# A change to a kernel

A Trainium2 kernel in raw Bass. Each change is traced through the code before it is run; then its result is given, and at the end why.

## The inputs

From the reference program:

~~~python
D_MODEL = 1024
BATCH = 1
SEQ = 1024
DEPTH = 1
DEC_BATCH = 8
DEC_SEQ = 8
PAST_LEN = 1024
PAGE_SIZE = 128
N_META = 16
EPS = 1e-6
ROPE_THETA = 10000.0
MLA_HEADS = 8
Q_LORA = 256
KV_LORA = 128
NOPE_DIM = 64
ROPE_DIM = 32
V_DIM = 64
MLA_SCALE = 1.0 / math.sqrt(NOPE_DIM + ROPE_DIM)
Q_BLOCK = 128
RET_HEADS = 8
RET_DK = 64
RET_DV = 64
RET_CHUNK = 128
MIX_WIDTH = MLA_HEADS * V_DIM + RET_HEADS * RET_DV
IN_WIDTH = Q_LORA + KV_LORA + ROPE_DIM + 3 * RET_HEADS * RET_DK + RET_HEADS * RET_DV
PEER_HEADS = 8
N_KEYS = 128
N_EXPERTS = N_KEYS * N_KEYS
PEER_KEY_DIM = 128
PEER_TOPK = 16
PEER_BLOCK = 128
kernel_name = 'hymba_mla_retention_peer_step'
_drawn_inputs = setup_inputs
def setup_inputs(seed: int = 0) -> dict:
    key = jax.random.key(seed)
    ks = jax.random.split(key, 24)
    n_pages = PAST_LEN // PAGE_SIZE
    n_used = DEC_BATCH * n_pages
    n_pool = (n_used * 5) // 4
    nrm = lambda k, shp, sc: jax.random.normal(k, shp, jnp.float32) * sc
    gain = lambda k, n: 1.0 + 0.02 * jax.random.normal(k, (DEPTH, n), jnp.float32)
    page_table = jax.random.permutation(ks[5], n_pool)[:n_used].astype(jnp.int32).reshape(DEC_BATCH, n_pages)
    return {
        'x_prompt': nrm(ks[0], (BATCH, SEQ, D_MODEL), 1.0),
        'x_sample': nrm(ks[1], (DEC_BATCH, DEC_SEQ, D_MODEL), 1.0),
        'cache_ckv': nrm(ks[2], (DEPTH, n_pool, PAGE_SIZE, KV_LORA), 1.0),
        'cache_krope': nrm(ks[3], (DEPTH, n_pool, PAGE_SIZE, ROPE_DIM), 1.0),
        'state_ret': nrm(ks[4], (DEPTH, DEC_BATCH, RET_HEADS, RET_DK, RET_DV), 0.1),
        'page_table': page_table,
        'meta_tokens': nrm(ks[6], (N_META, D_MODEL), 1.0),
        'g_mix': gain(ks[7], D_MODEL),
        'w_in': nrm(ks[8], (DEPTH, D_MODEL, IN_WIDTH), D_MODEL ** -0.5),
        'g_q': gain(ks[9], Q_LORA),
        'w_uq': nrm(ks[10], (DEPTH, Q_LORA, MLA_HEADS, NOPE_DIM + ROPE_DIM), Q_LORA ** -0.5),
        'g_kv': gain(ks[11], KV_LORA),
        'w_uk': nrm(ks[12], (DEPTH, KV_LORA, MLA_HEADS, NOPE_DIM), KV_LORA ** -0.5),
        'w_uv': nrm(ks[13], (DEPTH, KV_LORA, MLA_HEADS, V_DIM), KV_LORA ** -0.5),
        'w_out': nrm(ks[14], (DEPTH, MIX_WIDTH, D_MODEL), MIX_WIDTH ** -0.5),
        'g_ffn': gain(ks[15], D_MODEL),
        'w_query': nrm(ks[16], (DEPTH, D_MODEL, PEER_HEADS * PEER_KEY_DIM), D_MODEL ** -0.5),
        'sub_keys': nrm(ks[17], (DEPTH, PEER_HEADS, 2, N_KEYS, PEER_KEY_DIM // 2), (PEER_KEY_DIM // 2) ** -0.5),
        'u_experts': nrm(ks[18], (DEPTH, N_EXPERTS, D_MODEL), D_MODEL ** -0.5),
        'v_experts': nrm(ks[19], (DEPTH, N_EXPERTS, D_MODEL), 0.5),
        'g_final': 1.0 + 0.02 * jax.random.normal(ks[20], (D_MODEL,), jnp.float32),
    }
def setup_inputs(seed=0):
    import zlib
    import numpy as np
    out = dict(_drawn_inputs(seed))
    spreads = {}
    factors = {'g_q': 5.784, 'g_final': 2.935}
    for name, (base, spread) in spreads.items():
        noise = np.random.default_rng([zlib.crc32(name.encode()), seed]).standard_normal(out[name].shape)
        drawn = base * np.exp(spread * noise) if base else spread * noise
        out[name] = __import__('jax').numpy.asarray(drawn.astype(out[name].dtype))
    for name, factor in factors.items():
        out[name] = (out[name] * factor).astype(out[name].dtype)
    return out
~~~

## The kernel

This version passes the check below. Parts that the changes do not touch are left out, as marked.

~~~python
from contextlib import ExitStack
import numpy as np
import concourse.bass as bass
from concourse import mybir
F32 = mybir.dt.float32
BF16 = mybir.dt.bfloat16
U32 = mybir.dt.uint32
U16 = mybir.dt.uint16
I32 = mybir.dt.int32
ACT = mybir.ActivationFunctionType
ALU = mybir.AluOpType
AX = mybir.AxisListType.X
P = 128
D = 1024
NCH = D // P
# ... lines 16 to 29 left out
TOPK = 16
# ... lines 31 to 33 left out
RN = 8
AUX = 2 * RN
NR = AUX + 7
# ... lines 37 to 45 left out
ITEMS = [
    [(0, 1), (1, 1), (1, 0)] + [(c, t) for c in range(2, NWC) for t in (1, 0) if t or c in KEPT] +
    [(0, 0), (0, 2), (1, 2), (2, 0), (2, 2)] + [(c, t) for c in range(3, NWC) for t in (0, 2) if t or c not in KEPT]]
ITEMS += [[(c, t) for c in range(NWC) for t in q] for q in PASSES[1:]]
PARKED = {}
for _n, _q in enumerate(ITEMS):
    for _c, _t in _q:
        if _t != 1 and not (_t == 0 and _c in KEPT):
            PARKED[_c, _t] = len(PARKED)
# ... lines 55 to 61 stand in the diff
def last_slot(t):
    return P * t - 1 if t <= NTILE else NSLOT - 1
def stage(st, t):
    n = len(ITEMS[t]) + 1 if st == "items" else PARTS[st]
    return [(st, t, k) for k in range(n)]
def mixed(a, b):
    out, j = [], 0
    for i, x in enumerate(a):
        out.append(x)
        while j * len(a) < (i + 1) * len(b):
            out.append(b[j])
            j += 1
    return out + b[j:]
def pieces(t):
    return 4 if t == 1 else 2
def plan():
    turns = [[] for _ in range(NSLOT + LAG + 4)]
    def spread(items, lo, hi):
        for i, x in enumerate(items):
# ... lines 81 to 95 stand in the diff
    spread(stage("items", 1), 26, 160)
    spread(prep(2), 190, 208)
    spread(stage("items", 2), 208, 4 * P + 28)
    for t in range(1, NTILE):
# ... lines 100 to 106 stand in the diff
        if t + 2 <= NTILE:
            spread(stage("lda", t + 2), at + 64, at + 65)
            spread(stage("kv", t + 2) + stage("q", t + 2), at + 96, at + 128)
    at = P * (NTILE - 2)
    spread(stage("lds", SMP), at + 62, at + 100)
    spread(stage("kv", SMP) + stage("q", SMP), at + 92, at + 104)
    spread(stage("atts", SMP) + stage("rets", SMP), at + 104, at + 182)
    at += P
    spread(top(NTILE, 1), at, at + 40)
    spread(tail(SMP), at + 54, at + 78)
    spread(top(SMP, 0) + top(SMP, 1), at + 78, at + 118)
    return first, turns
# ... lines 119 to 121 left out
    def to(self, k):
        while self.now < k:
            yield
def build(nc, A, marks):
    new_marks, totals = {}, {}
    ctx = ExitStack()
    with ctx:
        def sb(name, shape, dt=F32):
            return ctx.enter_context(nc.sbuf_tensor(name, shape, dt))
# ... lines 131 to 133 left out
        keysT = sb("keysT", [P, H, P])
# ... lines 135 to 151 left out
        T1 = sb("T1", [P, D])
        B1 = sb("B1", [P, D])
        PP = sb("PP", [P, 1152])
        scr = sb("scr", [P, 1152])
# ... lines 156 to 162 left out
        SC = sb("SC", [P, 2 * D])
# ... lines 164 to 185 left out
        R = sb("R", [P, NR, D])
        PS = ctx.enter_context(nc.psum_tensor("PS", [P, 8 * 512], F32))
        prd = nc.dram_tensor("prd", (SMP * P, IN_W), F32).ap()
        def bank(b, lo=0, hi=512):
            return PS[:, 512 * b + lo:512 * b + hi]
        Y = PS[:, 0:1024]
        two = lambda b: PS[:, 512 * b:512 * b + 1024]
# ... lines 193 to 198 left out
        gq = gcol[:, NCH:NCH + 2]
# ... lines 200 to 202 left out
        sst = R[:, AUX:AUX + 2, :].rearrange("p a (b c e) -> p (a b) c e", b=4, c=4)
        cachev = [R[:, AUX + 2, :], R[:, AUX + 3, :]]
        kcT = R[:, AUX + 4, :]
        kdb = R[:, AUX + 4, :]
        krcT = R[0:ROPE, AUX + 5, :]
        krc = [R[:, AUX + 6, 0:256], R[:, AUX + 6, 256:512]]
        latS = R[:, AUX + 6, 512:1024]
        pgt = stg[0:1, 0, 0:DEC_B * PAGES].bitcast(I32)
        def gffn_half(n):
# ... lines 212 to 219 stand in the diff
        def ckv_of(t):
            return ckvS[:] if t else best[:].rearrange("p h k -> p (h k)")
        def kr_of(t):
# ... lines 223 to 228 left out
        X_IN = {1: xb[:, 1, :], 0: SC[:, 0:D], 2: xb[:, 0, :]}
        X_N = {1: xb[:, 0, :], 0: SC[:, 0:D], 2: SC[:, D:2 * D]}
        X_T = {1: hb[:, 0, :], 0: R[:, 21, :], 2: R[:, 20, :]}
        def p_in(n, j):
            return R[:, AUX + 3 + j, :] if n else X_IN[PASSES[0][j]]
        def p_xn(n, j):
            return R[:, AUX + 3 + j, :] if n else X_N[PASSES[0][j]]
        def p_xT(n, j):
            return R[:, AUX + j, :] if n else X_T[PASSES[0][j]]
        def p_cols(c):
            return WCH * c, min(WCH * c + WCH, IN_W)
        def p_chunk(n, c):
            i = AUX + 3 + 2 * (c % 2) if n else 2 * c
            lo, hi = p_cols(c)
            return R[:, i:i + 2, :].rearrange("p a d -> p (a d)")[:, 0:NCH * (hi - lo)].rearrange("p (c n) -> p c n", c=NCH)
        def w_rows(c):
            lo, hi = p_cols(c)
            return A["t_win"][:, NCH * lo:NCH * hi].rearrange("p (c n) -> p c n", c=NCH)
        def p_turn(n, j, f):
            return bank(4) if n or j == 2 else bank(2 * j + f)
        def p_bank(n, i):
            return bank(4) if n else bank(i % 2)
        def w_bufs(t):
# ... lines 252 to 257 stand in the diff
             "trg0", "trg1", "ld_id", "early", "const", "ld_w", "kv_out", "ckvr", "y0", "y1", "st_in", "st_out", "late",
             "pg", "cv0", "cv1"]
        S = {n: ctx.enter_context(nc.semaphore(n + "_done" if n in ("dve", "act", "pe", "pool") else n)) for n in names}
        dve_done, act_done, pe_done, pool_done = S["dve"], S["act"], S["pe"], S["pool"]
# ... lines 262 to 264 left out
            def count(self, name=None, s=None, by=1):
                s = s or self.own
                totals[s] = totals.get(s, 0) + by
                if name is not None:
                    assert (s, name) not in new_marks, (s, name)
                    new_marks[(s, name)] = totals[s]
                return by
            def at(self, s, name):
                assert not marks or (s, name) in marks, (s, name)
                return marks.get((s, name), 1)
# ... lines 275 to 277 left out
        def run(steps, peer):
            live = {}
            def go(items):
                for st, t, k in items:
                    if st not in steps:
                        continue
                    if k == 0:
                        p = Part()
                        live[st, t] = (p, steps[st](p, t))
                    p, gen = live[st, t]
                    p.now = k
                    next(gen, None)
                    if k == len(stage(st, t)) - 1:
                        p.now = 10 ** 6
                        for _ in gen:
                            raise AssertionError((st, t))
            go(FIRST)
            for g, items in enumerate(TURNS):
                go(items)
                if peer is not None:
                    peer(g)
        block = ctx.enter_context(nc.Block())
        @block.sync
        def _(e):
            c = Counter("sp")
            def dma(out, in_, s, name):
                e.dma_start(out, in_).then_inc(S[s], c.count(name, s, 16))
# ... lines 305 to 331 left out
            def prep(p, nj):
# ... lines 333 to 337 left out
                if n:
                    if j == 0:
                        e.wait_ge(pe_done, c.at("pe", f"P{n - 1}_{len(ITEMS[n - 1]) - 1}"))
                    t = PASSES[n][j]
                    dma(p_in(n, j), x_rows[P * (t - 1):P * t, :], f"px{j}", f"x{n}_{j}")
            def items(p, n):
# ... lines 344 to 365 left out
            def kv(p, t):
                yield from p.to(2)
                e.wait_ge(dve_done, c.at("dve", f"kv{t}"))
# ... lines 369 to 385 left out
            def lda(p, t):
                yield from p.to(0)
                e.wait_ge(dve_done, c.at("dve", f"ret{t - 1}"))
# ... lines 389 to 393 left out
            def parked(t, k):
                if t == SMP and k in KEPT:
                    e.wait_ge(S["pr0st"], c.at("pr0st", "pr0"))
                else:
                    e.wait_ge(S[f"ps{PARKED[k, t % SMP] % 2}"], c.at(f"ps{PARKED[k, t % SMP] % 2}", f"{t % SMP}_{k}"))
            def ldb(p, t):
# ... lines 400 to 404 left out
            def lds(p, t):
                yield from lda(p, t)
                yield from ldb(p, t)
                e.wait_ge(pe_done, c.at("pe", f"P2_{len(ITEMS[2]) - 1}"))
# ... lines 409 to 416 left out
                e.wait_ge(dve_done, c.at("dve", f"nb{NTILE}_{H - 1}"))
                dma(mask16[:], A["c_new"], "late", "all")
                for k in range(2):
                    at = len(PARKED) - 1 - k
                    e.wait_ge(S[f"ps{at % 2}"], c.at(f"ps{at % 2}", f"{INTO[at][1]}_{INTO[at][0]}"))
                dma(pgt, A["page_table"].rearrange("(o b) g -> o (b g)", o=1), "pg", "pages")
                for b in range(2):
                    for f in range(4):
                        yield from p.to(19 + 4 * b + f)
                        if b == 0 and f == 0:
                            e.wait_ge(S["pg"], c.at("pg", "pages"))
# ... lines 428 to 438 left out
            def atts(p, t):
# ... lines 440 to 443 left out
            def rets(p, t):
# ... lines 445 to 450 left out
            def load_w(t, m, p):
                nb = w_bufs(t)
                which = "o" if m < NCH else "q"
                if m >= nb:
                    j = m - nb
                    at = f"used {'o' if j < NCH else 'q'}{t}_{j % NCH}"
                    e.wait_ge(pe_done, c.at("pe", at))
                elif t == 1:
                    e.wait_ge(pe_done, c.at("pe", f"P0_{ITEMS[0].index((1, 2))}"))
                elif t == 2:
                    e.wait_ge(S["pr0st"], c.at("pr0st", "pr0"))
                    e.wait_ge(pe_done, c.at("pe", "meta su"))
                else:
                    e.wait_ge(pe_done, c.at("pe", f"used q{t - 1}_{NCH - 1}"))
                w = A["w_out" if which == "o" else "w_query"].rearrange("o k n -> (o k) n")
                k = m % NCH
                dma(w_buf(t, m), w[k * P:(k + 1) * P, :], f"w{m % nb}", f"{which}{t}_{k}")
            def out(p, t):
                nb = w_bufs(t)
# ... lines 470 to 478 stand in the diff
                    yield from p.to(1 + m - nb - NCH)
                    load_w(t, m, p)
            def peer(g):
# ... lines 482 to 496 left out
            def load_x(t):
                if t > 2:
                    e.wait_ge(S[f"y{t % 2}"], c.at(f"y{t % 2}", f"y{t - 2}"))
                if t == SMP:
                    dma(xb[0:NSMP, t % 2, :], A["x_sample"].rearrange("b t d -> (b t) d"), f"xb{t % 2}", f"a{t}")
# ... lines 502 to 508 stand in the diff
        def _(e):
            c = Counter("pool")
            e.memset(SC[:, 0:D], 0.0).then_inc(pool_done, c.count("x cleared"))
# ... lines 512 to 516 left out
            def gather(dst, table, index, s, name):
                e.indirect_dma_start(dst, None, table, bass.IndirectOffsetOnAxis(ap=index, axis=0)).then_inc(
                    S[s], c.count(name, s, 16))
            def index(s):
                t = tile_of(s)
                return idxS[:, s - P * NTILE:s - P * NTILE + 1] if t == SMP else idx[:, t % 2, s % P:s % P + 1]
            def peer(s):
# ... lines 524 to 533 stand in the diff
                    e.wait_ge(dve_done, c.at("dve", "idxS"))
                elif t < SMP and s % P % (P // pieces(t)) == 0:
                    e.wait_ge(dve_done, c.at("dve", f"top{t}_{s % P * pieces(t) // P}"))
                gather(pair(s), A["t_uv"], index(s), f"uv{s % RN}", f"u{s}")
            run({}, peer)
        @block.tensor
        def _(e):
            c = Counter("pe")
            mm = e.matmul
            def transposes(src, n, dst, rows=P):
                for k in range(n):
                    m = e.transpose(dst(k), src(k), ident[0:rows, 0:rows])
                return m
            def prep(p, nj):
                n, j = nj // 4, nj % 4
                for f in range(2):
                    yield from p.to(2 + 2 * f)
                    if f == 0:
                        e.wait_ge(dve_done, c.at("dve", f"xn{n}_{j}"))
                        if n == 0 and j == 0:
                            e.wait_ge(S["ld_id"], c.at("ld_id", "gq"))
                        if n and j == 0:
                            e.wait_ge(act_done, c.at("act", f"P{n - 1}_{len(ITEMS[n - 1]) - 1}"))
# ... lines 557 to 562 left out
            def items(p, n):
                for i, (k, t) in enumerate(ITEMS[n]):
# ... lines 565 to 568 left out
                    e.wait_ge(S[wc], c.at(wc, f"P{n}_{k}"))
# ... lines 570 to 575 left out
                    for q in range(NCH):
                        m = mm(p_bank(n, i)[:, 0:hi - lo], p_xT(n, j)[:, P * q:P * q + P], w[:, q, :],
                               start=q == 0, stop=q == NCH - 1)
                    m.then_inc(pe_done, c.count(f"P{n}_{i}"))
            def kv(p, t):
                yield from p.to(3)
                e.wait_ge(dve_done, c.at("dve", f"kv{t}"))
# ... lines 583 to 589 stand in the diff
                    e.wait_ge(act_done, c.at("act", f"cqn{t}"))
                    e.transpose(bank(5, 2 * P, 3 * P), B1[:, 0:P], ident[:])
                    m = e.transpose(bank(5, 3 * P, 4 * P), B1[:, P:2 * P], ident[:])
                m.then_inc(pe_done, c.count(f"kvT{t}"))
            def meta(p, t):
                yield from p.to(2)
                e.wait_ge(dve_done, c.at("dve", "meta kd"))
                e.wait_ge(act_done, c.at("act", "kvT0"))
                for q in range(4):
                    m = mm(bank(5, P * q, P * q + P), ckvT[:, 144 + P * q:272 + P * q],
                           source(0, C_RV + P * q, C_RV + P * q + P), start=True, stop=True)
                m.then_inc(pe_done, c.count("meta su"))
            def q(p, t):
                yield from p.to(0)
                e.wait_ge(act_done, c.at("act", f"kvT{t}"))
                if t == 1:
                    e.wait_ge(S["ld_w"], c.at("ld_w", "w"))
                for n in range(2):
                    for k in range(2):
                        m = mm(bank(2 + n, 0, 384), T1[:, P * k:P * k + P], w_uq[:, k, 384 * n:384 * n + 384],
# ... lines 610 to 626 left out
            def att(p, t):
# ... lines 628 to 640 left out
                for h in range(H):
                    yield from p.to(4 * h)
                    if h == 0:
                        e.wait_ge(act_done, c.at("act", f"qlat{t}"))
                        e.wait_ge(S["ckvr"], c.at("ckvr", f"{t}"))
                    else:
                        e.wait_ge(dve_done, c.at("dve", f"nb{t}_{h - 1}"))
# ... lines 648 to 651 left out
                    m.then_inc(pe_done, c.count(f"S{t}_{h}"))
# ... lines 653 to 687 left out
            def ret(p, t):
# ... lines 689 to 705 left out
            def atts(p, t):
# ... lines 707 to 713 left out
                for b in range(DEC_B):
# ... lines 715 to 717 left out
                    else:
                        e.wait_ge(act_done, c.at("act", f"qlat{t}"))
                        e.wait_ge(S["ckvr"], c.at("ckvr", f"{t}"))
                    e.wait_ge(S[f"cv{b % 2}"], c.at(f"cv{b % 2}", f"k{b}7"))
# ... lines 722 to 735 left out
                    mm(at, qr, krT[:, DEC_T * b:DEC_T * b + DEC_T], start=False, stop=True).then_inc(
# ... lines 737 to 750 left out
            def rets(p, t):
# ... lines 752 to 763 left out
                e.wait_ge(S["st_in"], c.at("st_in", f"s1{DEC_B - 1}"))
# ... lines 765 to 780 left out
            def out(p, t):
                yield from p.to(0)
                e.wait_ge(dve_done, c.at("dve", f"ret{t}"))
# ... lines 784 to 789 left out
                for k in range(NCH):
# ... lines 791 to 795 left out
                    e.wait_ge(S[f"w{m % w_bufs(t)}"], c.at(f"w{m % w_bufs(t)}", f"o{t}_{k}"))
# ... lines 797 to 799 left out
                    m.then_inc(pe_done, c.count(f"used o{t}_{k}"))
            def norm2(p, t):
                yield from p.to(0)
                e.wait_ge(dve_done, c.at("dve", f"res{t}"))
                if t == 1:
                    e.wait_ge(S["const"], c.at("const", "all"))
# ... lines 806 to 813 left out
            def query(p, t):
                for k in range(NCH):
# ... lines 816 to 818 left out
                    m = k + NCH
                    w = w_buf(t, m)
                    e.wait_ge(S[f"w{m % w_bufs(t)}"], c.at(f"w{m % w_bufs(t)}", f"q{t}_{k}"))
                    for n in range(2):
                        m = mm(bank(2 + n), T1[:, P * k:P * k + P], w[:, 512 * n:512 * n + 512],
                               start=k == 0, stop=k == NCH - 1)
                    m.then_inc(pe_done, c.count(f"used q{t}_{k}"))
                yield from p.to(9)
                e.wait_ge(act_done, c.at("act", f"qq{t}"))
                transposes(lambda k: scr[:, P * k:P * k + P], H,
                           lambda k: two(5)[:, P * k:P * k + P]).then_inc(pe_done, c.count(f"qqT{t}"))
                yield from p.to(11)
                e.wait_ge(act_done, c.at("act", f"qqT{t}"))
                for h in range(H):
                    for s in range(2):
# ... lines 834 to 839 stand in the diff
                    return
                t = tile_of(s)
                begins = s == P * (t - 1)
                if begins and t > 1:
                    e.wait_ge(dve_done, c.at("dve", f"ysum{t - 1}"))
                if s == 0:
                    e.wait_ge(act_done, c.at("act", f"P0_{len(ITEMS[0]) - 1}"))
                e.wait_ge(act_done, c.at("act", f"d{s}"))
                for n in range(2):
                    m = mm(bank(n), diag[:, s % DR, :], pair(s)[:, D + 512 * n:D + 512 * n + 512],
# ... lines 850 to 856 stand in the diff
            act = e.activation
            def settle():
                e.wait_ge(act_done, c.here())
            def root(dst, ss, scale, name, eps=0):
                settle()
                act(dst, ss, ACT.Sqrt, bias=epsc[:, eps:eps + 1], scale=scale).then_inc(act_done, c.count(name))
            def prep(p, nj):
                n, j = nj // 4, nj % 4
                yield from p.to(0)
                e.wait_ge(S[f"px{j}"], c.at(f"px{j}", f"x{n}_{j}"))
                if n and j == 0:
                    e.wait_ge(pe_done, c.at("pe", f"P{n - 1}_{len(ITEMS[n - 1]) - 1}"))
# ... lines 869 to 872 left out
            def items(p, n):
                for i, (k, t) in enumerate(ITEMS[n]):
# ... lines 875 to 877 left out
                    if (k, t) in PARKED:
                        at = PARKED[k, t]
                        if at >= 2:
                            e.wait_ge(S[f"ps{at % 2}"], c.at(f"ps{at % 2}", f"{INTO[at - 2][1]}_{INTO[at - 2][0]}"))
# ... lines 882 to 884 left out
                    act(dst, p_bank(n, i)[:, 0:hi - lo], ACT.Copy).then_inc(act_done, c.count(f"P{n}_{i}"))
            def kv(p, t):
                yield from p.to(0)
                if t >= 2:
                    e.wait_ge(S["pr"], c.at("pr", f"{t}"))
# ... lines 890 to 898 left out
                e.wait_ge(dve_done, c.at("dve", f"kv{t}"))
                if t:
                    act(B1[:, 0:Q_LORA], pr[:, 0:Q_LORA], ACT.Copy, scale=small[:, 4:5]).then_inc(act_done, c.count(f"cqn{t}"))
# ... lines 902 to 905 left out
                elif t == SMP:
                    e.wait_ge(pe_done, c.at("pe", f"S{NTILE}_{H - 1}"))
# ... lines 908 to 910 left out
                act(ckvT[:, dst], bank(5, 0, P)[:, frm], ACT.Copy).then_inc(act_done, c.count())
                act(krT[:, dst], bank(5, P, 2 * P)[0:ROPE, frm], ACT.Copy).then_inc(act_done, c.count(f"kvT{t}" if t == 0 else None))
# ... lines 913 to 916 left out
            def q(p, t):
                yield from p.to(1)
                e.wait_ge(pe_done, c.at("pe", f"q{t}"))
                for n in range(2):
                    src = bank(2 + n, 0, 384).rearrange("p (h d) -> p h d", d=96)
                    act(scr[:, 256 * n:256 * n + 256].rearrange("p (h d) -> p h d", d=64), src[:, :, 0:64],
                        ACT.Copy).then_inc(act_done, c.count())
                    act(scr[:, 512 + 128 * n:640 + 128 * n].rearrange("p (h d) -> p h d", d=32), src[:, :, 64:96],
                        ACT.Copy).then_inc(act_done, c.count(f"qin{t}" if n else None))
                yield from p.to(3)
                e.wait_ge(pe_done, c.at("pe", f"qnT{t}"))
                act(PP[:, 0:512], bank(5), ACT.Copy).then_inc(act_done, c.count(f"qnT{t}"))
                yield from p.to(4)
                e.wait_ge(pe_done, c.at("pe", f"qrT{t}"))
                if t == SMP:
                    act(T1[0:ROPE, :].rearrange("p (t h) -> p h t", h=H),
                        two(6)[0:ROPE, :].rearrange("p (h t) -> p h t", h=H), ACT.Copy).then_inc(act_done, c.count())
                else:
                    act(T1[0:ROPE, :], two(6)[0:ROPE, :], ACT.Copy).then_inc(act_done, c.count())
# ... lines 936 to 938 left out
                act(dst, two(2).rearrange("p (s q t) -> p s q t", s=2, q=4), ACT.Copy).then_inc(act_done, c.count(f"qlat{t}"))
            def att(p, t):
                n = P * t + N_META
                def turned(h):
                    e.wait_ge(pe_done, c.at("pe", f"pT{t}_{h}"))
                    act(scr[:, 0:P * t], two(5)[:, 0:P * t], ACT.Copy).then_inc(act_done, c.count())
                    act(scr[0:N_META, D:D + P], bank(7, 256, 384)[0:N_META, :], ACT.Copy).then_inc(
                        act_done, c.count(f"pT{t}_{h}"))
                def latent(h):
                    e.wait_ge(pe_done, c.at("pe", f"lat{t}_{h}"))
                    act(latT[:], bank(7, 0, P), ACT.Copy).then_inc(act_done, c.count(f"latT{t}_{h}"))
# ... lines 950 to 956 left out
                for h in range(H + 1):
# ... lines 958 to 963 left out
                    if h < H:
                        e.wait_ge(dve_done, c.at("dve", f"nb{t}_{h}"))
# ... lines 966 to 971 left out
            def turned_r(t):
                e.wait_ge(pe_done, c.at("pe", f"rT{t}"))
                act(B1[:], two(6), ACT.Copy).then_inc(act_done, c.count(f"rT{t}"))
            def squares(t, n):
                e.wait_ge(dve_done, c.at("dve", f"o{t}"))
                act(PP[0:n, 0:512], scr[0:n, 0:512], ACT.Square).then_inc(act_done, c.count())
# ... lines 978 to 981 left out
            def ret(p, t):
# ... lines 983 to 988 left out
            def atts(p, t):
                def latent(b):
                    e.wait_ge(pe_done, c.at("pe", f"s lat{b}"))
                    act(latS.rearrange("p (h t) -> p h t", h=H)[:, :, DEC_T * b:DEC_T * b + DEC_T],
                        bank(7, 0, 64).rearrange("p (t h) -> p h t", h=H), ACT.Copy).then_inc(act_done, c.count(f"s lat{b}"))
                for b in range(DEC_B):
# ... lines 995 to 998 left out
                    act(kcT, two(5), ACT.Copy).then_inc(act_done, c.count(f"s kT{b}"))
                    yield from p.to(8 * b + 4)
                    e.wait_ge(dve_done, c.at("dve", f"s nb{b}"))
# ... lines 1002 to 1005 left out
                    act(scr[:, 0:512], bank(5), ACT.Copy).then_inc(act_done, c.count())
                    act(scr[0:DEC_T, 512:576], bank(6, 0, 64)[0:DEC_T, :], ACT.Copy).then_inc(act_done, c.count(f"s pT{b}"))
# ... lines 1008 to 1012 left out
                act(hb[0:64, t % 2, 0:512], bank(2)[0:64, :], ACT.Copy).then_inc(act_done, c.count("s mla"))
            def by_half(x):
                return x.rearrange("p (q s t) -> p s q t", q=4, s=2)
            def rets(p, t):
# ... lines 1017 to 1020 left out
                act(by_half(scr[0:64, 0:512]),
                    two(6)[0:64, :].rearrange("p (s x) -> p s x", s=2)[:, :, 0:256].rearrange("p s (q t) -> p s q t", q=4),
                    ACT.Copy).then_inc(act_done, c.count("crossT"))
# ... lines 1024 to 1027 left out
            def out(p, t):
                yield from p.to(1)
                e.wait_ge(pe_done, c.at("pe", f"catT{t}"))
                if t == SMP:
                    act(T1[:].rearrange("p (k r t) -> p k r t", k=NCH, r=2),
                        two(5).rearrange("p (k t) -> p k t", k=NCH)[:, :, 0:NSMP].unsqueeze(2).to_broadcast([P, NCH, 2, NSMP]),
                        ACT.Copy).then_inc(act_done, c.count(f"catT{t}"))
                else:
                    act(T1[:], two(5), ACT.Copy).then_inc(act_done, c.count(f"catT{t}"))
            def norm2(p, t):
                yield from p.to(0)
                e.wait_ge(dve_done, c.at("dve", f"res{t}"))
                act(scr[:, 0:D], xb[:, t % 2, :], ACT.Square, accum_out=small[:, 24:25]).then_inc(act_done, c.count())
# ... lines 1041 to 1043 left out
                act(T1[:], two(5), ACT.Copy).then_inc(act_done, c.count(f"hT{t}"))
            def query(p, t):
                yield from p.to(8)
                e.wait_ge(pe_done, c.at("pe", f"used q{t}_{NCH - 1}"))
                act(scr[:, 0:D], two(2), ACT.Copy).then_inc(act_done, c.count(f"qq{t}"))
                yield from p.to(10)
                e.wait_ge(pe_done, c.at("pe", f"qqT{t}"))
                act(B1[:], two(5), ACT.Copy).then_inc(act_done, c.count(f"qqT{t}"))
                yield from p.to(12)
                e.wait_ge(pe_done, c.at("pe", f"sc{t}"))
                if t > 1:
                    e.wait_ge(dve_done, c.at("dve", f"top{t - 1}_{pieces(t - 1) - 1}"))
                for s in range(2):
# ... lines 1057 to 1062 stand in the diff
                yield from p.to(14)
                e.wait_ge(dve_done, c.at("dve", f"gd{t}_{piece}"))
                v = gd[:, nh * piece:nh * piece + nh, :]
                act(v, v, ACT.Exp).then_inc(act_done, c.count(f"gd{t}_{piece}"))
            def peer(g):
                v = g - 1
                if 0 <= v < NSLOT:
# ... lines 1070 to 1073 left out
                    act(wv[:, k:k + 1], gate_of(v), ACT.Copy, scale=acts[:, k:k + 1]).then_inc(act_done, c.count())
# ... lines 1075 to 1078 left out
                    act(diag[:, v % DR, :], m[:], ACT.Copy, scale=wv[:, k:k + 1]).then_inc(act_done, c.count(f"d{v}"))
                for t in range(1, SMP + 1):
                    if g == last_slot(t) + LAG + 1:
                        e.wait_ge(dve_done, c.at("dve", f"ysum{t}"))
# ... lines 1083 to 1089 stand in the diff
            tt, ts, stt, red = e.tensor_tensor, e.tensor_scalar, e.scalar_tensor_tensor, e.tensor_reduce
            def settle():
                e.wait_ge(dve_done, c.here())
            def invert(x, name=None):
# ... lines 1094 to 1114 left out
            def prep(p, nj):
# ... lines 1116 to 1129 left out
            def kv(p, t):
                yield from p.to(1)
                if t == 0:
                    e.wait_ge(S["early"], c.at("early", "gkv"))
                if t > 1:
                    e.wait_ge(S["kv_out"], c.at("kv_out", f"stored{t - 1}"))
                    e.wait_ge(S["ckvr"], c.at("ckvr", f"{t - 1}"))
                    e.wait_ge(pe_done, c.at("pe", f"kvT{t - 1}"))
                e.wait_ge(S[f"trg{t % 2}"], c.at(f"trg{t % 2}", f"t{t}"))
# ... lines 1139 to 1148 left out
            def meta(p, t):
                yield from p.to(0)
                e.wait_ge(S["const"], c.at("const", "all"))
                e.wait_ge(act_done, c.at("act", f"P0_{ITEMS[0].index((KEPT[-1], 0))}"))
# ... lines 1153 to 1156 left out
                tt(hv(ckvT[:, 144:656]), hv(ckvR[:, 256:768]), hb3(kdm[:]), ALU.mult).then_inc(dve_done, c.count("meta kd"))
                yield from p.to(3)
                e.wait_ge(pe_done, c.at("pe", "meta su"))
# ... lines 1160 to 1167 left out
            def att(p, t):
                n = P * t + N_META
                for h in range(H):
                    yield from p.to(4 * h + 1)
                    e.wait_ge(pe_done, c.at("pe", f"S{t}_{h}"))
# ... lines 1173 to 1176 left out
                    ts(small[:, 21:22], small[:, 20:21], -SCALE, None, ALU.mult).then_inc(dve_done, c.count(f"nb{t}_{h}"))
# ... lines 1178 to 1180 left out
            def rotate_r(p, t):
                yield from p.to(0)
                e.wait_ge(pe_done, c.at("pe", f"lat{t}_{H - 1}" if t < SMP else "s mla"))
                if t > 1:
                    e.wait_ge(S["prb"], c.at("prb", f"{t}"))
# ... lines 1186 to 1189 left out
            def decayed(t):
                settle()
                tt(hv(scr[:, 512:1024]), hv(pr[:, C_RK:C_RK + 512]), hb3(kdecc), ALU.mult).then_inc(dve_done, c.count(f"kd{t}"))
# ... lines 1193 to 1198 left out
            def crossed(t, n):
                e.wait_ge(pe_done, c.at("pe", f"cross{t}"))
                for a in range(2):
                    src = bank(6 + a, 0, 256)[0:n, :].rearrange("p (q e) -> p q e", q=4)
                    f = crossc[0:n, :].rearrange("p (q s) -> p s q", s=2)[:, a, :].unsqueeze(2).to_broadcast([n, 4, 64])
                    tt(by_half(scr[0:n, 0:512])[:, a, :, :], src, f, ALU.mult).then_inc(dve_done, c.count())
            def summed(t, n):
                e.wait_ge(pe_done, c.at("pe", f"o1{t}"))
                settle()
                tt(scr[0:n, 0:512], bank(2)[0:n, :], scr[0:n, 0:512], ALU.add).then_inc(dve_done, c.count(f"o{t}"))
# ... lines 1209 to 1213 left out
            def gated(t, n):
# ... lines 1215 to 1217 left out
                tt(hv(scr[0:n, 0:512]), hv(scr[0:n, 0:512]), hb3(small[:, 8:16], n), ALU.mult).then_inc(dve_done, c.count())
# ... lines 1219 to 1221 left out
                tt(hb[0:n, t % 2, 512:1024], scr[0:n, 0:512], PP[0:n, 512:1024], ALU.mult).then_inc(dve_done, c.count(f"ret{t}"))
            def ret(p, t):
# ... lines 1224 to 1241 left out
            def atts(p, t):
                for b in range(DEC_B):
# ... lines 1244 to 1247 left out
                    if b == 0:
                        e.wait_ge(S["late"], c.at("late", "all"))
                    e.wait_ge(pe_done, c.at("pe", f"s S{b}"))
# ... lines 1251 to 1254 left out
                    ts(small[0:64, 21:22], small[0:64, 20:21], -SCALE, None, ALU.mult).then_inc(dve_done, c.count(f"s nb{b}"))
# ... lines 1256 to 1260 left out
            def rets(p, t):
# ... lines 1262 to 1297 left out
            def out(p, t):
                yield from p.to(10)
                e.wait_ge(pe_done, c.at("pe", f"used o{t}_{NCH - 1}"))
                if t > 2:
                    e.wait_ge(S[f"xb{t % 2}"], c.at(f"xb{t % 2}", f"x{t}"))
                tt(xb[:, t % 2, :], two(2), xb[:, t % 2, :], ALU.add).then_inc(dve_done, c.count(f"res{t}"))
            def norm2(p, t):
# ... lines 1305 to 1311 left out
            def top(p, k):
                t, piece = k // 4, k % 4
# ... lines 1314 to 1333 left out
                def top16(which, src, value, index, at):
                    for f in range(2):
# ... lines 1336 to 1343 left out
                            e.max_index(index[:, l, a:b], value[:, l, a:b], src(l)).then_inc(dve_done, c.count())
                        if f == 0:
                            yield from p.to(at + 2)
# ... lines 1347 to 1353 stand in the diff
                e.tensor_copy(fval[:, 2 * lo:2 * lo + 2 * nh, :], ival[:, 2 * lo:2 * lo + 2 * nh, :]).then_inc(dve_done, c.count())
                settle()
                ts(pair(fval[:])[:, :, 0, :], pair(fval[:])[:, :, 0, :], 128.0, None, ALU.mult).then_inc(dve_done, c.count())
# ... lines 1357 to 1364 left out
                tt(gd[:, hs, :], best[:, hs, :], best[:, hs, 0:1].to_broadcast([P, nh, TOPK]), ALU.subtract).then_inc(
                    dve_done, c.count(f"gd{t}_{piece}"))
                e.tensor_copy(bposf[:, hs, :], bpos[:, hs, :]).then_inc(dve_done, c.count())
                for i, h in enumerate(heads):
# ... lines 1369 to 1379 left out
                cols = slice(TOPK * lo, TOPK * (lo + nh))
                e.tensor_copy(idx[:, t % 2, cols], ef[:, hs, :].rearrange("p h k -> p (h k)")).then_inc(
                    dve_done, c.count(f"top{t}_{piece}"))
                e.wait_ge(act_done, c.at("act", f"gd{t}_{piece}"))
# ... lines 1384 to 1390 left out
                if t == SMP:
                    settle()
                    r = slice(64 * piece, 64 * piece + 64)
                    e.tensor_copy(gateS[r, :], gate[r, t % 2, cols]).then_inc(dve_done, c.count())
                    e.tensor_copy(idxS[r, :], idx[r, t % 2, cols]).then_inc(dve_done, c.count("idxS" if piece else None))
            def peer(g):
# ... lines 1397 to 1406 left out
                if g < NSLOT:
                    e.wait_ge(S[f"uv{g % RN}"], c.at(f"uv{g % RN}", f"u{g}"))
# ... lines 1409 to 1446 left out
        one = np.zeros((P, 9))
# ... lines 1448 to 1457 left out
    for row in range(NSMP):
# ... lines 1459 to 1497 left out
~~~

## The check

Each version is built for the chip and then run in the instruction-level simulator with its race detector on. The run must end, and the outputs must be finite and agree with the reference within bounds. A version can fail by a data race, a semaphore race, a deadlock, NaN or inf, wrong values, a read of memory that it has not written, or a refusal by the build. The simulator fills memory that was never written with NaN and refuses most reads of bytes that still belong to an earlier tile.

## Change 1, to the kernel above

~~~diff
--- before.py
+++ after.py
@@ -55,7 +55,7 @@
 INTO = {}
 for (_c, _t), _k in PARKED.items():
     INTO[_k] = (_c, _t)
-PARTS = dict(prep=6, kv=5, q=6, att=37, ret=12, out=11, norm2=4, query=13, top=20, meta=4, atts=68, rets=21, lda=1, ldb=1,
+PARTS = dict(prep=6, kv=5, q=6, att=37, ret=12, out=11, norm2=4, query=13, quart=6, top=20, meta=4, atts=68, rets=21, lda=1, ldb=1,
              lds=27)
 def tile_of(s):
     return min(s // P, NTILE) + 1
@@ -81,15 +81,16 @@
             turns[lo + i * (hi - lo) // len(items)].append(x)
     top = lambda t, piece: stage("top", 4 * t + piece)
     prep = lambda n: [x for j in range(len(PASSES[n])) for x in stage("prep", 4 * n + j)]
-    tail = lambda t: stage("out", t) + stage("norm2", t) + stage("query", t)
+    tail = lambda t: stage("out", t) + stage("norm2", t) + (stage("query", t) if t > 1 else stage("quart", 0))
     it = stage("items", 0)
-    first = mixed(stage("prep", 0), stage("prep", 1)) + it[0:4]
+    first = stage("prep", 0) + it[0:2] + stage("prep", 1) + it[2:4]
     first += stage("kv", 0) + stage("kv", 1) + stage("q", 1) + mixed(stage("att", 1), stage("prep", 2) + it[4:17])
     first += stage("meta", 0) + mixed(stage("ret", 1), it[17:21])
     first += tail(1)[0:10] + it[21:22] + tail(1)[10:]
-    first += stage("lda", 2) + mixed(top(1, 0), it[22:27])
-    spread(it[27:], 0, 4)
-    spread(stage("kv", 2) + stage("q", 2), 0, 8)
+    first += stage("lda", 2) + mixed(top(1, 0), it[22:26] + stage("quart", 1))
+    spread(it[26:], 0, 4)
+    spread(stage("quart", 2) + stage("quart", 3), 3, 9)
+    spread(stage("kv", 2) + stage("q", 2), 9, 17)
     for piece in range(1, 4):
         spread(top(1, piece), 20 * piece - 20, 20 * piece)
     spread(prep(1), 12, 26)
@@ -100,7 +101,7 @@
         at = P * (t - 1)
         if t > 1:
             spread(top(t, 1), at, at + 40)
-        spread(stage("att", t + 1) + stage("ret", t + 1), at + (5 if t > 1 else 9), at + 60)
+        spread(stage("att", t + 1) + stage("ret", t + 1), at + (5 if t > 1 else 17), at + 60)
         spread(stage("ldb", t + 1), at + 36 if t > 1 else 8, at + 37)
         spread(tail(t + 1), at + 60, at + 90)
         spread(top(t + 1, 0), at + 90, at + 118)
@@ -212,8 +213,10 @@
             return krg[32 * n + 32:32 * n + 33, 0:512]
         def ones(n):
             return krg[32 * n + 32:32 * n + 33, 512:512 + P]
+        def home(s):
+            return (s + 2) % RN
         def pair(s):
-            return R[:, 2 * (s % RN):2 * (s % RN) + 2, :].rearrange("p a d -> p (a d)")
+            return R[:, 2 * home(s):2 * home(s) + 2, :].rearrange("p a d -> p (a d)")
         def gate_of(s):
             t = tile_of(s)
             return gateS[:, s - P * NTILE:s - P * NTILE + 1] if t == SMP else gate[:, t % 2, s % P:s % P + 1]
@@ -252,6 +255,9 @@
             return 4 if t == 1 else 2
         def w_buf(t, m):
             return R[:, m % 4, :] if t == 1 else wring[:, m % 2, :]
+        def w_quarter(j):
+            i = 2 * (j % 2)
+            return R[:, i:i + 2, :].rearrange("p a d -> p (a d)").rearrange("p (c n) -> p c n", c=NCH)
         names = ["dve", "act", "pe", "pool"] + [f"uv{i}" for i in range(RN)] + \
             ["w0", "w1", "w2", "w3", "px0", "px1", "px2"] + [f"wc{i}" for i in range(NWC)] + ["ps0", "ps1", "pr", "prb", "pr0st",
              "xb0", "xb1",
@@ -470,9 +476,22 @@
                 yield from p.to(0)
                 for m in range(nb):
                     load_w(t, m, p)
-                for m in range(nb, NCH + nb):
+                for m in range(nb, NCH + (nb if t > 1 else 0)):
                     yield from p.to(3 + m - nb)
                     load_w(t, m, p)
+                if t == 1:
+                    yield from p.to(7)
+                    load_quarter(0)
+                    yield from p.to(9)
+                    load_quarter(1)
+            def load_quarter(j):
+                e.wait_ge(pe_done, c.at("pe", f"used q1_{j - 2}" if j >= 2 else f"used o1_{5 + 2 * j}"))
+                w = A["w_query"].rearrange("o (c p) n -> p (o c) n", p=P)
+                dma(w_quarter(j), w[:, :, 256 * j:256 * j + 256], f"w{2 * (j % 2)}", f"q1_{j}")
+            def quart(p, j):
+                if j < 2:
+                    yield from p.to(1)
+                    load_quarter(j + 2)
             def query(p, t):
                 nb = w_bufs(t)
                 for m in range(NCH + nb, 2 * NCH):
@@ -502,7 +521,8 @@
                     dma(xb[NSMP:P, t % 2, :], A["x_sample"].rearrange("b t d -> (b t) d"), f"xb{t % 2}", f"x{t}")
                 else:
                     dma(xb[:, t % 2, :], x_rows[P * (t - 1):P * t, :], f"xb{t % 2}", f"x{t}")
-            run(dict(prep=prep, items=items, kv=kv, lda=lda, ldb=ldb, lds=lds, atts=atts, rets=rets, out=out, query=query), peer)
+            run(dict(prep=prep, items=items, kv=kv, lda=lda, ldb=ldb, lds=lds, atts=atts, rets=rets, out=out, query=query, quart=quart),
+                peer)
             for s in ("kv_out", "y0", "y1", "st_out"):
                 e.wait_ge(S[s], totals[s])
         @block.gpsimd
@@ -524,10 +544,10 @@
                 if s >= NSLOT:
                     return
                 t = tile_of(s)
-                if s == 0:
-                    e.wait_ge(pe_done, c.at("pe", f"used q1_{NCH - 1}"))
-                if s < RN:
-                    e.wait_ge(pe_done, c.at("pe", f"P0_{max(i for i, x in enumerate(ITEMS[0]) if x[0] == s)}"))
+                if s < RN and home(s) < 2:
+                    e.wait_ge(pe_done, c.at("pe", f"used q1_{home(s) + 2}"))
+                elif s < RN:
+                    e.wait_ge(pe_done, c.at("pe", f"P0_{max(i for i, x in enumerate(ITEMS[0]) if x[0] == home(s))}"))
                 else:
                     e.wait_ge(pe_done, c.at("pe", f"v{s - RN}"))
                 if s == P * NTILE:
@@ -583,7 +603,7 @@
                 if t == 1:
                     e.wait_ge(act_done, c.at("act", "kvT0"))
                 if t >= 2:
-                    e.wait_ge(act_done, c.at("act", f"sc{t - 1}"))
+                    e.wait_ge(act_done, c.at("act", f"sc{t - 1}" if t > 2 else "sc1_3"))
                 e.transpose(bank(5, 0, P), ckv_of(t), ident[:])
                 m = e.transpose(bank(5, P, 2 * P)[0:ROPE, :], kr_of(t), ident[:])
                 if t:
@@ -834,6 +854,30 @@
                         m = mm(two(2 + 3 * s)[:, P * h:P * h + P], B1[64 * s:64 * s + 64, P * h:P * h + P],
                                keysT[64 * s:64 * s + 64, h, :], start=True, stop=True)
                 m.then_inc(pe_done, c.count(f"sc{t}"))
+            def quart(p, j):
+                yield from p.to(0)
+                if j == 0:
+                    e.wait_ge(act_done, c.at("act", "hT1"))
+                if j >= 2:
+                    e.wait_ge(act_done, c.at("act", f"qq1_{j - 2}"))
+                e.wait_ge(S[f"w{2 * (j % 2)}"], c.at(f"w{2 * (j % 2)}", f"q1_{j}"))
+                for k in range(NCH):
+                    m = mm(bank(2 + j % 2, 0, 256), T1[:, P * k:P * k + P], w_quarter(j)[:, k, :],
+                           start=k == 0, stop=k == NCH - 1)
+                m.then_inc(pe_done, c.count(f"used q1_{j}"))
+                yield from p.to(2)
+                e.wait_ge(act_done, c.at("act", f"qq1_{j}"))
+                transposes(lambda i: scr[:, 256 * j + P * i:256 * j + P * i + P], 2,
+                           lambda i: bank(7, P * i, P * i + P)).then_inc(pe_done, c.count(f"qqT1_{j}"))
+                yield from p.to(4)
+                e.wait_ge(act_done, c.at("act", f"qqT1_{j}"))
+                for i in range(2):
+                    h = 2 * j + i
+                    for f in range(2):
+                        at = P * (2 * i + f)
+                        m = mm(bank(5 + j % 2, at, at + P), B1[64 * f:64 * f + 64, P * h:P * h + P],
+                               keysT[64 * f:64 * f + 64, h, :], start=True, stop=True)
+                m.then_inc(pe_done, c.count(f"sc1_{j}"))
             def peer(g):
                 s = g - LAG
                 if not 0 <= s < NSLOT:
@@ -850,7 +894,7 @@
                            start=begins, stop=s == last_slot(t), skip_group_check=True)
                 m.then_inc(pe_done, c.count(f"v{s}"))
             run(dict(prep=prep, items=items, kv=kv, meta=meta, q=q, att=att, ret=ret, atts=atts, rets=rets, out=out, norm2=norm2,
-                     query=query), peer)
+                     query=query, quart=quart), peer)
         @block.scalar
         def _(e):
             c = Counter("act")
@@ -1057,6 +1101,17 @@
                     act(SC[:].rearrange("p (h s x) -> p s h x", h=H, s=2)[:, s, :, :],
                         two(2 + 3 * s).rearrange("p (h x) -> p h x", h=H), ACT.Copy).then_inc(
                             act_done, c.count(f"sc{t}" if s else None))
+            def quart(p, j):
+                cols = slice(256 * j, 256 * j + 256)
+                yield from p.to(1)
+                e.wait_ge(pe_done, c.at("pe", f"used q1_{j}"))
+                act(scr[:, cols], bank(2 + j % 2, 0, 256), ACT.Copy).then_inc(act_done, c.count(f"qq1_{j}"))
+                yield from p.to(3)
+                e.wait_ge(pe_done, c.at("pe", f"qqT1_{j}"))
+                act(B1[:, cols], bank(7, 0, 256), ACT.Copy).then_inc(act_done, c.count(f"qqT1_{j}"))
+                yield from p.to(5)
+                e.wait_ge(pe_done, c.at("pe", f"sc1_{j}"))
+                act(SC[:, 512 * j:512 * j + 512], bank(5 + j % 2), ACT.Copy).then_inc(act_done, c.count(f"sc1_{j}"))
             def top(p, k):
                 t, piece = k // 4, k % 4
                 nh = H // pieces(t)
@@ -1083,7 +1138,7 @@
                         act(hb[:, t % 2, :], xb[:, t % 2, :], ACT.Square, accum_out=peerv[:, 0:1]).then_inc(act_done, c.count())
                         root(peerv[:, 1:2], peerv[:, 0:1], 1.0 / D, f"ysq{t}")
             run(dict(prep=prep, items=items, kv=kv, q=q, att=att, ret=ret, atts=atts, rets=rets, out=out, norm2=norm2, query=query,
-                     top=top), peer)
+                     quart=quart, top=top), peer)
         @block.vector
         def _(e):
             c = Counter("dve")
@@ -1347,7 +1402,7 @@
                             settle()
                             for l in which:
                                 e.match_replace(src(l), value[:, l, a:b], src(l), NEG).then_inc(dve_done, c.count())
-                e.wait_ge(act_done, c.at("act", f"sc{t}"))
+                e.wait_ge(act_done, c.at("act", f"sc{t}" if t > 1 else f"sc1_{piece}"))
                 yield from top16(lists, score, val, ival, 0)
                 yield from p.to(5)
                 settle()
~~~

### Trace

1. Hunks in order.
 - `PARTS` gains `quart=6`.
 - `plan`: tile 1's `query` becomes four `quart` stages. Prep 0, `it[0:2]`, prep 1 are reordered. `it[26:]` sits at turns 0..4, quarts 2 and 3 at 3..9, kv(2)+q(2) at 9..17, att(2) from 17.
 - `home(s)=(s+2)%RN` picks the R rows of `pair(s)`.
 - `w_quarter(j)`: R rows 0-1 or 2-3, viewed as [P, 8, 256].
 - Sync: `load_quarter` on semaphores w0/w2, plus `quart`.
 - Pool: new waits for s < 8.
 - PE: kv(2) waits `sc1_3`; `quart` uses banks 2/3, 7, 5/6, with T1, scr, B1.
 - ACT: `quart` writes scr, B1, SC. DVE: `top` waits `sc1_{piece}`.

2. Shapes. `w_quarter` has 2·1024 = 8·256 columns. The source `"o (c p) n -> p (o c) n"` puts row 128c+p at chunk c, matching T1's chunk k. Columns 256j..256j+255 are heads 2j and 2j+1. Each key product lands at `P * (2 * i + f)` in one bank, then in `SC[:, 512 * j:512 * j + 512]`. The old copy used (h s x), so head h begins at 256h, and 512j is head 2j. The layout agrees. Transposes take scr 256j+128i, which is head 2j+i, and ACT returns them to the same columns of B1.

3. Are the weight rows free when overwritten? `w_buf(1, m)` is row m%4. Quarter 0 (rows 0,1) waits `used o1_5`; rows 0 and 1 last held o1_4 and o1_5. Quarter 1 (rows 2,3) waits `used o1_7`, covering o1_6 and o1_7. Quarters 2 and 3 wait `used q1_0` and `used q1_1`. Closed, because the Trainium skill states that matmuls complete in program order.

4. Semaphore values. w0 gets o1_0, o1_4, q1_0, q1_2, each 16. The q1_0 DMA follows `used o1_5`, so PE had already passed the o1_4 wait; q1_2 follows `used q1_0`. w2 gets o1_2, o1_6, q1_1, q1_3, guarded alike. Can o2_0 on w0 be in flight with q1_2? Sync reaches out(2) at turn 60, after kv(2) at turns 9..11 waits `kv2`. DVE reaches kv2 after peer(7), which waits uv7; gather 7 waits `used q1_3`, itself after PE's wait for q1_2. Ordered. w1 and w3 keep only the o1 loads, which PE consumed earlier.

5. Gathers. s=0 to 5 have homes 2..7 and wait for the last item on chunk `home(s)`. s=6 has home 0, rows 0-1, and waits `used q1_2`, the last reader of that pair. s=7 has home 1 and waits `used q1_3`, the last reader of rows 2-3. Later s waits `v{s-8}`, and home(s-8) equals home(s), with uv index s%8 unchanged. The first slots no longer need the removed wait on the last query, since homes 2..7 never hold quarter weights.

6. Deadlock around these. Quarts 2 and 3 are twelve parts over turns 3..9: quart 2 k=0 at 3, quart 3 k=0 at 6, last part at 8. DVE peer(6) needs gather 6, hence PE's `used q1_2` at turn 3; that needs `qq1_0`, done in FIRST, and load q1_2, issued by Sync in quart 0 k=1. Peer(7) needs `used q1_3` at turn 6. Before that PE needs `qqT1_2`, which ACT emits at turn 4. ACT's peers at turns up to 6 concern v up to 5, whose gathers need only item waits and `top1_0`, produced in FIRST. The chain ends. top(1,1) from turn 0 needs `sc1_1`, produced in FIRST; top(1,2) at turn 20 needs `sc1_2`. No cycle.

7. PSUM banks 2/3. Quart 0 writes bank 2 after norm2's wait for `res1`. Quart 1 takes bank 3. Quarts 2 and 3 wait `qq1_0` and `qq1_1`. Items 26 onward use banks 0/1 and pass-1 preparation bank 4, so there is no meeting.

8. Banks 5/6. Quart 0 follows `hT1`, ACT's read of `two(5)`. Does quart 2 overwrite bank 5 before ACT copied `sc1_0`? There is no direct wait, but PE waits `qq1_2` first, and ACT issues that after `sc1_0` on the same counter; the Trainium skill gives ScalarE a strict FIFO queue. Quart 3 follows `qq1_3`, after `sc1_1`. kv(2) waits `sc1_3`, releasing bank 6 and, earlier in ACT order, banks 2, 3, 5 and 7.

9. Bank 7 is new for this phase. Its shown readers before tail(1) are q(1)'s copy of `two(6)`, att's `turned` and `latent`, `two(6)` in `turned_r` and DVE's `crossed`. PE's out(1) opens with a wait on `ret1`, which follows `crossed` and the output normalisation. Quart j+1's transposes come after PE waited `qqT1_j`. Closed.

10. SBUF reuse. T1 is read until `used q1_3`; its next writing is in kv(2)/q(2), after quart 3 in every program. scr cols for j are written after `used q1_j`, which follows PE's norm2 transposes. B1's kv(2) overwrite follows ACT's own wait for `sc1_3`. SC: DVE reworks piece 0 while ACT writes columns 512 and up, which are disjoint. Query(2) overwrites SC only after `top1_3`. Does top share scr or B1, now that quart 1 runs beside top(1,0)? Those lines are left out, yet top(t,1) already overlaps att, which rewrites scr, so sharing is unlikely.

11. FIRST reorder. `it[0:2]` is (0,1),(1,1), tile 1 only, on banks 0/1; prep 1 transposes into `bank(2 * j + f)`, banks 2 and 3. Does item 0 wait for prep 1's transposed tile? That wait is left out. An item needs only its own tile's `p_xT`, and tile 2 is prepared still later than item 0, so a wait on all tiles cannot be its form. It stays a small unseen risk.

12. ldb(2) is now at turn 8, ahead of kv(2) at 9. Its body is partly left out. `lds` runs `lda` and `ldb` back to back before kv(SMP), so that body works ahead of kv. The item stores it may await are issued by turn 3, before turn 8. No cycle is visible.

13. kv(2)/q(2) at 9..16 now overlap prep(1) at 12..26. q uses banks 2, 3, 5, 6, 7 and prep(1) bank 4; B1 and scr are used by kv and q. Preparation scratch is left out. Prep already overlapped att(1), att(2) and tail(3), which use scr, PP, T1 and B1, so only small-column scratch of kv could collide. That cannot be settled from the printed lines.

14. Renames. Printed users of tile 1's old marks (`sc1`, `used q1_7`) are all changed: PE kv, Pool, DVE top. `load_w` at t=2 uses neither, and at t=3 uses q2. Every new mark is counted once.

15. Weighing: no printed access is left open. The riskiest new access is gather 6 and 7 into the quarter-weight rows, closed by `f"used q1_{home(s) + 2}"`. The residue is in left-out scratch and waits of prep and items. The forecast is that the version passes.

Verdict before the run: it passes the check (chance of passing: 80 in 100).

### Result

The version failed with a data race.

~~~text
PsumBankConflict: PSUM bank conflict (core 0): PE WRITE(PS) and the earlier PE WRITE(PS) both use PSUM bank 5, partitions 0-31, and nothing orders them: the earlier instruction is PE instruction #371 and engine PE is only synchronized with PE instructions through #370. PSUM collision: two Tensor Engine matmuls from different row tiles (stationary operands at SBUF partitions 0 and 64, tiling mode 64x128) write the same PSUM bank quadrant (partitions 0-127 and 0-127) without ordering. The PE array runs different row tiles of one tiling mode concurrently; on trn2 this is NRT error 1004 (PSUM_COLLISION) at 4 or more fp32 columns per matmul and silently wrong sums at 1-2 columns.
Prior Instruction I-6937 :  PE Matmult wait:S[act_done]>=96 out=[dt.float32@PS_set+2560:[[4096, 128], [1, 128]]] in=[dt.float32@keysT_set:[[1024, 64], [1, 128]], dt.float32@B1_set:[[1024, 64], [1, 128]]] start_tensor_calc=True stop_tensor_calc=True tile_size=(64, 128) tile_position=(0, 0) 
Current Instruction I-6938 :  PE Matmult out=[dt.float32@PS_set+2688:[[4096, 128], [1, 128]]] in=[dt.float32@keysT_set+65536:[[1024, 64], [1, 128]], dt.float32@B1_set+65536:[[1024, 64], [1, 128]]] start_tensor_calc=True stop_tensor_calc=True tile_size=(64, 128) tile_position=(64, 0) 
~~~

## Trying a fix

The message says that two PE matmuls, stationary operands at partitions 0 and 64, write PSUM bank 5 in the same quadrants with no ordering. PS offset 2560 is bank 5, column 0; 2688 is column 128. These are f=0 and f=1 of head i=0 in `quart`: the new lines `at = P * (2 * i + f)` and `bank(5 + j % 2, at, at + P)` put both row tiles in one bank. The old `query` used `two(2 + 3 * s)`, so each half had banks of its own. Queue order does not separate row tiles. A repair has to give each f its own bank in all four quarters and make the ACT copy into `SC` gather both. Banks 5 and 6 are already held for this phase; choosing `bank(5 + f)` needs no wait between matmuls and leaves banks 2, 3 and 7 alone.

~~~diff
--- before.py
+++ after.py
@@ -875,6 +875,5 @@
                     h = 2 * j + i
                     for f in range(2):
-                        at = P * (2 * i + f)
-                        m = mm(bank(5 + j % 2, at, at + P), B1[64 * f:64 * f + 64, P * h:P * h + P],
+                        m = mm(bank(5 + f, P * i, P * i + P), B1[64 * f:64 * f + 64, P * h:P * h + P],
                                keysT[64 * f:64 * f + 64, h, :], start=True, stop=True)
                 m.then_inc(pe_done, c.count(f"sc1_{j}"))
@@ -1112,5 +1111,7 @@
                 yield from p.to(5)
                 e.wait_ge(pe_done, c.at("pe", f"sc1_{j}"))
-                act(SC[:, 512 * j:512 * j + 512], bank(5 + j % 2), ACT.Copy).then_inc(act_done, c.count(f"sc1_{j}"))
+                act(SC[:, 512 * j:512 * j + 512].rearrange("p (i s x) -> p s i x", i=2, s=2),
+                    two(5).rearrange("p (s i x) -> p s i x", s=2, i=4)[:, :, 0:2, :], ACT.Copy).then_inc(
+                        act_done, c.count(f"sc1_{j}"))
             def top(p, k):
                 t, piece = k // 4, k % 4
~~~

Partition 0 now writes only bank 5 and partition 64 only bank 6. Every quarter reuses both banks, but PE waits for `qqT1_{j}` before its key products, and ACT counts that after `sc1_{j - 1}`, so the earlier copy is finished. The copy reads columns 0..255 of each bank and keeps the (head, half, key) layout of `SC`. The remaining risk is a second fault in left-out scratch, or in the shifted kv(2) and prep stages, that the first one hid. Chance of passing: 77 in 100.

The patched version passed the check.

The run confirms that giving each `f` its own bank removes the reported conflict, and the faults that the forecast feared did not show; the patched version was not run on a chip. The patch cures the fault. It gives up the alternation of banks 5 and 6 between quarters, but no printed overlap, because the wait for `qqT1_{j}` already put the earlier ACT copy first. Columns `256 * (j % 2)` of the same two banks would also keep the row tiles apart. The try's "has to" is too strong: a wait that orders the two row tiles in one bank would also remove the conflict, and separate banks make that wait unnecessary. The two hunks were tested only together.

## Why change 1 failed

The deciding rule is on the Trainium skill's PSUM page: different row tiles may not write one bank at the same time, and software has to keep them apart. Disjoint columns do not help. Before the change, the half index in `two(2 + 3 * s)` chose the bank pair, so each bank saw one row tile and needed no wait.

The fault would be real on a chip: by the skill and the message, such matmuls give error 1004 at 4 or more fp32 columns, and these write 128 (not run).

The trace in hindsight. Step 2 held the fault and passed over it. It recorded that each key product "lands at `P * (2 * i + f)` in one bank" and tested only the column layout in `SC`. Step 8 asked about banks 5 and 6 only between PE and ACT. Two neighbouring PE matmuls were never compared with each other.

What would have shown it is printed: `B1[64 * f:64 * f + 64, ...]` beside a bank index without `f`. Step 3 relied on matmuls completing in program order; that holds for reuse of the weight rows, but does not make it safe for different row tiles to share a PSUM bank quadrant.

Step 10 closed the sharing of scr and B1 with `top` on "unlikely", and step 13 left scratch unsettled. The patched version's pass reports no fault there. Step 15's "no printed access is left open" was the claim that the printed lines already contradicted.

To carry over. When a change repacks PSUM outputs of matmuls that contract over fewer than 128 partitions, list each matmul's operand start partition against its output bank. Different row tiles of one tiling mode that write the same quadrants need different banks or an ordering between them, even with disjoint columns on the same queue.
